# A change to a kernel

A Trainium2 kernel in raw Bass. Each change is traced through the code before it is run; then its result is given, and at the end why.

## The inputs

From the reference program:

~~~python
D_MODEL = 1024
BATCH = 1
SEQ = 128
DEPTH = 2
DEC_BATCH = 1
DEC_SEQ = 512
PAST_LEN = 128
GRID_W = 64
N_EVEN = (DEPTH + 1) // 2
N_ODD = DEPTH // 2
HA_HEADS = 4
HA_DK = 128
HA_DV = 128
HA_W = HA_HEADS * HA_DK
CHUNK = 32
MLA_HEADS = 8
MLA_DN = 64
MLA_DR = 32
MLA_DV = 64
MLA_Q_RANK = 384
MLA_KV_RANK = 256
ROPE_BASE = 10000.0
Q_BLOCK = 128
AB_IN = 5 * HA_W + MLA_Q_RANK + MLA_KV_RANK + MLA_DR
AB_OUT = HA_HEADS * HA_DV + MLA_HEADS * MLA_DV
AB_SPLITS = (HA_W, 2 * HA_W, 3 * HA_W, 4 * HA_W, 5 * HA_W, 5 * HA_W + MLA_Q_RANK, 5 * HA_W + MLA_Q_RANK + MLA_KV_RANK)
SC_W = 512
SC_K = 3
CF_W = 512
CF_K = 31
CD_IN = 3 * SC_W + 2 * CF_W
CD_OUT = SC_W + CF_W
CD_SPLITS = (SC_W, 2 * SC_W, 3 * SC_W, 3 * SC_W + CF_W)
N_GROUPS = 4
EXP_PER_GROUP = 8
N_EXPERTS = N_GROUPS * EXP_PER_GROUP
EXP_FF = 128
TOP_K = 2
ALPHA = (2.0 * DEPTH) ** 0.25
BETA = (8.0 * DEPTH) ** -0.25
LN_EPS = 1e-5
RMS_EPS = 1e-6
F32 = jnp.float32
~~~

The reference program's inputs, by name, type and shape:

~~~text
x_prompt: float32 [1, 128, 1024]
x_sample: float32 [1, 512, 1024]
state_hgrn_fwd: float32 [1, 1, 4, 128, 128]
state_hgrn_bwd: float32 [1, 1, 4, 128, 128]
cache_mla_ckv: float32 [1, 1, 128, 256]
cache_mla_krope: float32 [1, 1, 128, 32]
c: float32 [1, 1024]
c_ctx: float32 [1024]
mod_w: float32 [2, 1024, 6144]
mod_b: float32 [2, 6144]
ln_g: float32 [2, 2, 1024]
ln_b: float32 [2, 2, 1024]
ab_w_in: float32 [1, 1024, 3232]
ab_w_out: float32 [1, 1024, 1024]
hgrn_lb_logits: float32 [2, 2, 512]
hgrn_norm_g: float32 [1, 128]
mla_q_norm_g: float32 [1, 384]
mla_w_uq: float32 [1, 384, 768]
mla_kv_norm_g: float32 [1, 256]
mla_w_ukv: float32 [1, 256, 1024]
cd_w_in: float32 [1, 1024, 2560]
cd_w_out: float32 [1, 1024, 1024]
sc_conv_w: float32 [1, 3, 512]
cf_conv_w: float32 [1, 31, 512]
cf_conv_b: float32 [1, 512]
cf_ln_g: float32 [1, 512]
cf_ln_b: float32 [1, 512]
moe_w_group: float32 [2, 1024, 4]
moe_w_expert: float32 [2, 1024, 32]
moe_w_gate: float32 [2, 32, 1024, 128]
moe_w_up: float32 [2, 32, 1024, 128]
moe_w_down: float32 [2, 32, 128, 1024]
~~~

## The kernel

This version passes the check below. Parts that the changes do not touch are left out, as marked.

~~~python
import concourse.bass as bass
from concourse import mybir
from contextlib import ExitStack
import numpy as np
D = 1024
KD = D // 128
NT = 5
NLAT = 512
NTOK = 640
CH = 32
HA, DK = 4, 128
MH, DN, DR, DV = 8, 64, 32, 64
QR, KVR = 384, 256
# ... lines 14 to 16 left out
LN_EPS, RMS_EPS = 1e-5, 1e-6
# ... lines 18 to 22 left out
NOROW = 8192.0
SL = 64
NEXTRA = 4 * (((2 * NTOK) // (SL + 1) + 3) // 4)
# ... lines 26 to 35 stand in the diff
    COFF[_n] = (_at, _at + _w)
    _at += _w
NCONST = _at
def constants():
    c = np.zeros((128, NCONST), np.float32)
# ... lines 41 to 52 left out
    perm = np.zeros((32, 32))
# ... lines 54 to 92 left out
def psum_groups():
    g = [("vec",)]
    for l in range(2):
# ... lines 96 to 105 stand in the diff
            for n, (h, t) in enumerate(steps):
                if h + 1 < MH and t == 0:
                    g += [("k", h + 1), ("q", h + 1)]
# ... lines 109 to 140 left out
def build(nc, A, O):
# ... lines 142 to 147 left out
    with ctx:
        def sb(name, shape, dt=f32):
            return ctx.enter_context(nc.sbuf_tensor(name, shape, dt))
        def sem(name):
            return ctx.enter_context(nc.semaphore(name))
        C = sb("consts", [128, NCONST])
        X = sb("x_tm", [128, NT, D])
        HT = sb("h_cm", [128, KD, NTOK])
        OT = sb("mix_cm", [128, KD, NTOK])
        W = sb("weights", [128, 3 * 4096])
# ... lines 158 to 162 left out
        MC = sb("mod_cols", [128, 2, 2, KD, 2])
        CT = sb("c_cm", [128, KD, 32])
        MBC = sb("mod_bias_cols", [128, 32])
        VC = sb("vectors_cm", [128, 43])
# ... lines 167 to 170 left out
        SS = sb("square_sums", [128, NT, 2])
        GF = sb("slots_of_tokens_f", [128, 2, NT])
        RR = sb("rms_scale", [128, NT, 2])
        MXS = sb("softmax_max", [128, 3, 2])
        SUM = sb("softmax_sum", [128, 3, 2])
        DEC = sb("chunk_decay", [128, 2, 20])
        ZERO = sb("zero_state", [128, 128])
        HSS = sb("head_square_sums", [128, 2, 10])
        ST6 = sb("ln_stats", [128, 2, 2, 6])
        MV = sb("ln_mean_var", [128, 2, 2])
# ... lines 181 to 186 stand in the diff
        RS = sb("router_small", [128, 10, 8])
        O4 = sb("group_onehot", [128, NT, 4])
# ... lines 189 to 195 left out
        PS = ctx.enter_context(nc.psum_tensor("ps", [128, 4, 1024], f32))
        def const(name, rows=slice(0, 128)):
            a, b = COFF[name]
            return C[rows, a:b]
        ident = const("ident")
        HD = nc.dram_tensor("h_rows", [NTOK, D], f32).ap()
        MODD = nc.dram_tensor("mod_rows", [2, 2, 6 * D], f32).ap()
# ... lines 203 to 215 stand in the diff
                                                 sem("h_exp"), sem("h_mul"))
        h_vm, h_s0, d_state = sem("h_vm"), sem("h_s0"), sem("d_state")
        o_gate = sem("o_gate")
        o_var, o_sd, o_ready = sem("o_var"), sem("o_sd"), sem("o_ready")
        ln_var, ln_sd, x_ready, h_ready = sem("ln_var"), sem("ln_sd"), sem("x_ready"), sem("h_ready")
        d_ln = sem("d_ln")
        d_mr, d_g1, d_r = [sem(f"d_mr{i}") for i in range(2)], sem("d_g1"), sem("d_r")
        tap_diag = sem("tap_diag")
        d_hst = [sem(f"d_hst{i}") for i in range(2)]
        d_wr = sem("d_wr")
        rt_hot, d_lnb, wr_folded, rows_ready = sem("rt_hot"), sem("d_lnb"), sem("wr_folded"), sem("rows_ready")
        rt_exp_in, rt_exp, rt_mask, rt_ready = sem("rt_exp_in"), sem("rt_exp"), sem("rt_mask"), sem("rt_ready")
        d_y = [sem(f"d_y{t}") for t in range(NT)]
        pair_diag, eps_ready, mod_folded, h_half, row_mean, row_var = (sem("pair_diag"), sem("eps_ready"), sem("mod_folded"), sem("h_half"),
                                                           sem("row_mean"), sem("row_var"))
        ln_shift, ln_normed = sem("ln_shift_ready"), sem("ln_normed")
# ... lines 232 to 241 left out
        def ps(*name):
            return PS[:, GROUP[name] % 4, :]
        def open_group(pe, *name):
            n = GROUP[name]
            if n >= 4:
                pe.wait_ge(slot_free[n % 4], n // 4)
        def close_group(ins, *name):
            ins.then_inc(slot_full[GROUP[name] % 4], 1)
        def filled(eng, *name):
            eng.wait_ge(slot_full[GROUP[name] % 4], GROUP[name] // 4 + 1)
        def release(ins, *name):
            ins.then_inc(slot_free[GROUP[name] % 4], 1)
        def emptied(eng, *name):
            eng.wait_ge(slot_free[GROUP[name] % 4], GROUP[name] // 4 + 1)
# ... lines 256 to 263 left out
        def at_least(eng, which, value):
            if not isinstance(value, int) or value > 0:
                eng.wait_ge(which, value)
        MB = [C[0:2, COFF["cos"][0]:COFF["cos"][1]], C[0:2, COFF["sin"][0]:COFF["sin"][1]], MB2[:, :]]
        V1, V2, V3 = GR[0:96, 0:128], GR[0:43, 128:256], GR[0:124, 256:384]
        def z(a, n):
            return Z[:, a:a + n]
        CQ = z(0, 3360).rearrange("p (t c) -> p t c", t=NT)
        CQT = z(3360, 1920).rearrange("p (r t) -> p r t", r=3)
        CKVT = z(5280, 1536).rearrange("p (r t) -> p r t", r=2)
        VT = z(6816, 3072).rearrange("p (t c) -> p t c", t=6)
        KT = z(9888, 1536).rearrange("p (b t) -> p b t", b=2)
        QT = z(11424, 1280).rearrange("p (b t) -> p b t", b=2)
# ... lines 277 to 282 stand in the diff
        OTF = OT[:, :, :].rearrange("p a b -> p (a b)")
        OB = OTF[:, 0:2560].rearrange("p (t c) -> p t c", t=NT)
        HQ = z(0, 2560).rearrange("p (h t) -> p h t", h=4)
        HF = [z(2560 + 2560 * d, 2560).rearrange("p (h t) -> p h t", h=4) for d in range(2)]
        HV = z(7680, 2560).rearrange("p (t c) -> p t c", t=NT)
# ... lines 288 to 309 left out
        XG = z(10240, 2048).rearrange("p (b d) -> p b d", b=2)
# ... lines 311 to 332 left out
        CXP = z(2560, 4 * CXW).rearrange("p (j t) -> p j t", j=4)
        UP = z(5300, 4 * CXW).rearrange("p (j t) -> p j t", j=4)
# ... lines 335 to 338 left out
        def state_before(i, n, step, hh):
            if step:
                return ST[:, i % 2, hh, step - 1, :]
            if n == 0:
# ... lines 343 to 362 stand in the diff
        def proj_item(name, s, last, w, a, b):
# ... lines 364 to 376 stand in the diff
        for c in range(4, 11):
            mod_item(0, c, 2)
# ... lines 379 to 384 left out
        for c in range(12):
            mod_item(1, c, (c + 2) % 3)
        for c in range(2):
# ... lines 388 to 394 stand in the diff
            proj_item(("wo", 1, c), (c + 2) % 3, ("y", 1, 4), A["cd_w_out"][0], c * 512, c * 512 + 512)
        LAST_IN_SLOT1 = list(in_slot)
        def rows_stored(l, c):
            return sum(1 for k in range(12 * l + c + 1) if k % 2 == c % 2 and k % 12 >= 4)
        def weights(pe, *name):
            it = WITEM[name]
            pe.wait_ge(w_full[it["slot"]], it["value"])
            return slot3(it["slot"])
        NP0 = NE // 2
        EXPERT_AT = [[(W, 0), (W, 3072)], [(W, 6144), (W, 9216)],
                     [(HTF, 0), (HTF, 3072)], [(Z, 1024), (OTF, 0)]]
        def expert_gu(p, i):
            words, at = EXPERT_AT[p][i]
            return words[:, at:at + 2048]
        def expert_down(p, i):
            words, at = EXPERT_AT[p][i]
            if p == 2 and i == 1:
                return z(0, 1024)
            return words[:, at + 2048:at + 3072]
# ... lines 414 to 420 stand in the diff
                if last[0] != "mod":
                    filled(sp, *last)
# ... lines 423 to 426 left out
                else:
                    emptied(sp, "modr", l, c)
                    sp.dma_start(MODD[l, :, c * 512:c * 512 + 512], MR[0:2, c % 2, :]).then_inc(d_mr[c % 2], 16)
            def load_rows(l, idx, dst, done):
                sp.dma_start(dst, MODD[l, :, idx * D:(idx + 1) * D].partition_broadcast(128)).then_inc(done, 16)
            def load_item(n):
# ... lines 433 to 435 left out
                for dst, src in it["parts"]:
                    sp.dma_start(dst, src).then_inc(w_full[it["slot"]], 16)
            def load_expert(l, e, p, i, first, second):
# ... lines 439 to 447 left out
                sp.dma_start(expert_gu(p, i)[:, 0:1024], g).then_inc(m[f"{first}{p}"], 16)
                sp.dma_start(expert_gu(p, i)[:, 1024:2048], u).then_inc(m[f"{first}{p}"], 16)
                sp.dma_start(expert_down(p, i), dn).then_inc(m[f"{second}{p}"], 16)
            for l in range(2):
# ... lines 452 to 465 stand in the diff
                    retire(LAST_IN_SLOT0[1])
                    for i in range(2):
                        sp.wait_ge(d_mr[i], 16 * 8)
                    filled(sp, "ho", 3, 4)
                    load_rows(0, 2, G1, d_g1)
                else:
                    retire(LAST_IN_SLOT1[1])
                    sp.wait_ge(cd_out, 4)
                    sp.wait_ge(cd_out_v, 1)
# ... lines 475 to 500 left out
                for t in range(NT):
                    for k in range(2):
                        sp.dma_start(YB[k][:, t, :], YD[k * NTOK + t * 128:k * NTOK + (t + 1) * 128, :]).then_inc(d_y[t], 16)
            for t in range(NT):
                sp.wait_ge(x_ready, 15 + t + 1)
                dst = O["y_sample"][0, t * 128:(t + 1) * 128, :] if t < 4 else O["y_prompt"][0]
                sp.dma_start(dst, X[:, t, :]).then_inc(d_out, 16)
            sp.wait_ge(d_out, 16 * NT)
        @block.gpsimd
        def _(pool):
            steps = [0]
            def chain(ins):
                steps[0] += 1
                ins.then_inc(pool_step, 1)
                pool.wait_ge(pool_step, steps[0])
            pool.dma_start(V2[16:19, :], A["mla_q_norm_g"][0].rearrange("(k p) -> k p", p=128)).then_inc(d_vec, 16)
            pool.dma_start(V2[19:23, :], A["cf_conv_b"][0].rearrange("(k p) -> k p", p=128)).then_inc(d_vec, 16)
            pool.dma_start(V2[23:27, :], A["cf_ln_g"][0].rearrange("(k p) -> k p", p=128)).then_inc(d_vec, 16)
# ... lines 519 to 528 stand in the diff
            nc.gpsimd.memset(VM[:, :, :, :, :], 0.0).then_inc(h_zero, 1)
            nc.gpsimd.memset(SC[:, :, :, :, :], 0.0).then_inc(h_zero, 1)
# ... lines 531 to 535 left out
            for u in range(4):
# ... lines 537 to 540 left out
                for n in range(NT):
# ... lines 542 to 545 left out
                    for j in range(4):
                        r = slice(32 * j, 32 * j + 32)
                        src = HV[r, t, 256 * hp:256 * hp + 256].rearrange("p (h v) -> p h v", h=2)
                        nc.gpsimd.tensor_copy(VM[r, i % 2, :, j, :], src).then_inc(h_vm, 1)
                emptied(pool, "hd", u, 4)
                pool.dma_start(state_out[d][2 * hp:2 * hp + 2].rearrange("h k v -> k h v"),
                               CAR[:, (5 * u + 4) % 3, :, :]).then_inc(d_state, 16)
# ... lines 553 to 559 stand in the diff
                    pool.wait_ge(o_gate, 1)
            filled(pool, "ho", 3, 4)
            pool.dma_start(X[:, 0:4, :], A["x_sample"][0].rearrange("(t p) d -> p t d", p=128)).then_inc(d_xr, 16)
            pool.dma_start(X[:, 4, :], A["x_prompt"][0]).then_inc(d_xr, 16)
            for l in range(2):
                m = MS[l]
                if l == 1:
                    pool.wait_ge(x_ready, 10)
                    for i in range(4 * PE_TAPS):
                        j, k = i // PE_TAPS, CFK - PE_TAPS + i % PE_TAPS
                        nc.gpsimd.tensor_scalar(DG[i], ident, CW[:, 4 * k + j:4 * k + j + 1], None, ALU.mult).then_inc(tap_diag, 1)
# ... lines 571 to 645 left out
                if l == 0:
                    pool.wait_ge(d_lnb, 32)
                    filled(pool, "xT", 1, 4)
                    for t in range(NT):
                        chain(nc.gpsimd.tensor_tensor(X[:, t, :], X[:, t, :], LNR[:, 0, :], ALU.mult))
                        nc.gpsimd.tensor_tensor(X[:, t, :], X[:, t, :], LNR[:, 1, :], ALU.add).then_inc(x_ready, 1)
# ... lines 652 to 654 left out
        def _(act):
            steps = [0]
            def chain(ins):
                steps[0] += 1
# ... lines 659 to 675 stand in the diff
            act.dma_start(V3[:, :], A["cf_conv_w"][0].rearrange("t (k p) -> (t k) p", p=128)).then_inc(d_vec_a, 16)
            act.dma_start(V1[16:48, :], A["mod_b"][:, 0:2048].rearrange("l (r p) -> l r p", p=128)).then_inc(d_vec_a, 16)
            for i, (a, b) in enumerate(((0, 1), (0, 0), (1, 0))):
                act.dma_start(V1[48 + 16 * i:56 + 16 * i, :], A["ln_g"][a, b].rearrange("(k p) -> k p", p=128)).then_inc(d_vec_a, 16)
                act.dma_start(V1[56 + 16 * i:64 + 16 * i, :], A["ln_b"][a, b].rearrange("(k p) -> k p", p=128)).then_inc(d_vec_a, 16)
            act.wait_ge(d_vec_a, 16 * 11)
# ... lines 682 to 684 left out
            def h_evac1(t):
                g = 0 if t < 4 else 1
                filled(act, "xT", 1, t)
                for k in range(KD if t < 4 else 4):
# ... lines 689 to 710 stand in the diff
                release(A_(KT[0:64, b, :], ps("k", h)[0:64, 0:768], ACT.Copy), "k", h)
                filled(act, "q", h)
                ins = A_(QT[0:96, b, :], ps("q", h)[0:96, 0:640], ACT.Copy)
# ... lines 714 to 716 left out
            for h in range(MH):
                for t in range(NT):
# ... lines 719 to 725 left out
                    release(A_(PB[:, b, 0:nk], ps("s", h, t)[:, 0:nk], ACT.Exp, bias=MXS[:, b3, 1:2], scale=SCALE,
                               accum_out=SUM[:, b3, 0:1]), "s", h, t)
# ... lines 728 to 747 left out
            for u in range(4):
# ... lines 749 to 761 left out
                for n in range(NT):
# ... lines 763 to 768 left out
                    if u == 3 and n == 2:
                        act.wait_ge(o_var, 1)
                        A_(HSS[:, 0, :], HSS[:, 0, :], ACT.Sqrt).then_inc(o_sd, 1)
# ... lines 772 to 775 left out
                if d == 0:
                    filled(act, "ho", u, 4)
                    release(A_(HO[:, 4, 256 * hp:256 * hp + 256], ps("ho", u, 4)[:, 0:256], ACT.Copy), "ho", u, 4)
            act.wait_ge(o_var, 2)
            A_(HSS[:, 1, :], HSS[:, 1, :], ACT.Sqrt).then_inc(o_sd, 1)
            act.wait_ge(d_state, 64)
# ... lines 782 to 788 stand in the diff
                A_(RSD[:, b, 0:1], MV[:, b, 1:2], ACT.Sqrt, bias=EPS[:, :]).then_inc(ln_sd, 1)
                act.wait_ge(ln_shift, q + 1)
                A_(X[:, t, :], ZT[:, b, :], ACT.Identity, bias=NB[:, b:b + 1], scale=RSD[:, b, 1:2]).then_inc(ln_normed, 1)
            for l in range(2):
                m = MS[l]
                if l == 1:
                    act.wait_ge(cd_pad, 6)
                    for c in CD_ORDER:
                        f = ACT.Sigmoid if c == 4 else ACT.Copy
                        for j in range(4):
                            filled(act, "cd", c, j)
                            src = ps("cd", c, j)
# ... lines 801 to 815 left out
                    for j in range(4):
                        act.wait_ge(cd_u, j + 1)
                        A_(OT[:, 4 + j, 0:512], CO[:, j, 0:512], ACT.Silu, bias=VC[:, 27 + j:28 + j], scale=VC[:, 23 + j:24 + j])
                        A_(OT[:, 4 + j, 512:640], CO[:, j, 527:655], ACT.Silu, bias=VC[:, 27 + j:28 + j],
                           scale=VC[:, 23 + j:24 + j]).then_inc(cd_out, 1)
# ... lines 821 to 866 left out
        def _(dve):
            steps = [0]
            V = nc.vector
            def chain(ins):
                steps[0] += 1
                ins.then_inc(vec_step, 1)
                dve.wait_ge(vec_step, steps[0])
# ... lines 874 to 881 left out
                release(V.tensor_copy(MR[:, c % 2, :], ps("mod", l, c)[:, 0:512]), "mod", l, c)
            def mod_sum(l, c):
                filled(dve, "modr", l, c)
                s = WITEM[("mod", l, c)]["slot"]
                dve.wait_ge(w_full[s], WITEM[("mod", l, c)]["value"])
                release(V.scalar_tensor_tensor(out=MR[0:2, c % 2, :], in0=ps("modr", l, c)[0:2, 0:512],
                                               scalar=float(c // 2 == 4), in1=MB[s], op0=ALU.add, op1=ALU.add), "modr", l, c)
            def mod_columns(l, c):
                filled(dve, "modb", l, c)
                i, half = c // 2, c % 2
                src = ps("modb", l, c)[:, 0:8].rearrange("p (k g) -> p k g", g=2)
                at = 16 * l + 8 * i + 4 * half
                bias = MBC[:, at:at + 4].unsqueeze(2).to_broadcast([128, 4, 2])
                release(V.scalar_tensor_tensor(out=MC[:, l, i, 4 * half:4 * half + 4, :], in0=src, scalar=float(i), in1=bias,
# ... lines 896 to 911 stand in the diff
            dve.wait_ge(vec_step, steps[0])
# ... lines 913 to 918 stand in the diff
            release(ins, "vec")
            chain(V.tensor_tensor(LBS[:, 2, :], VC[:, 0:8], VC[:, 8:16], ALU.max))
            chain(V.tensor_tensor(LBS[:, 0, :], VC[:, 0:8], LBS[:, 2, :], ALU.subtract))
            V.tensor_tensor(LBS[:, 1, :], VC[:, 8:16], LBS[:, 2, :], ALU.subtract).then_inc(lb_exp_in, 1)
# ... lines 923 to 927 left out
            dve.wait_ge(d_const, 16)
            for k in range(2):
                for t in range(NT):
                    ins = V.tensor_scalar(PAY[:, k, t:t + 1], const("pidx"), 128.0 * t + k * NTOK + 1.0, None, ALU.add)
# ... lines 932 to 957 stand in the diff
            chain(V.tensor_tensor(ROT2[rp, :], KRS[rp, :], cosr, ALU.mult))
            emptied(dve, "krP")
# ... lines 960 to 965 stand in the diff
                release(V.tensor_tensor(ROT1[rp, :], ps("qP", h)[rp, 0:512], sinr, ALU.mult), "qP", h)
                emptied(dve, "q", h)
                chain(V.tensor_tensor(ROT2[rp, :], QT[rp, b, 0:512], cosr, ALU.mult))
                emptied(dve, "qP", h)
                V.tensor_tensor(QT[rp, b, 0:512], ROT1[rp, :], ROT2[rp, :], ALU.add).then_inc(q_rot, 1)
# ... lines 971 to 1016 left out
            def head_norm_scale(hp):
# ... lines 1018 to 1020 left out
                scale = HSS[:, hp, :].rearrange("p (t h) -> p t h", t=NT).unsqueeze(3).to_broadcast([128, NT, 2, 128])
# ... lines 1022 to 1124 left out
            def gated_convolutions():
# ... lines 1126 to 1133 left out
                for k in range(CFK - PE_TAPS):
                    for j in range(4):
                        src = UP[:, j, k:k + 655]
# ... lines 1137 to 1147 left out
                for k in range(SCK):
                    for j in range(4):
                        for t0, p0, w in segs:
                            src = CXP[:, j, p0 + k - 1:p0 + k - 1 + w]
# ... lines 1152 to 1180 left out
            for l in range(2):
# ... lines 1182 to 1234 left out
                        release(V.tensor_copy(LGBIAS, ps("bias", l, 0)[:, 0:72].rearrange("p (g n) -> p g n", g=2)), "bias", l, 0)
# ... lines 1236 to 1280 left out
                chain(V.tensor_tensor_scan(XE[:, 0:32], const("ones")[:, 0:32], NXB[:, 0:32], 0.0, ALU.mult, ALU.add))
                chain(V.scalar_tensor_tensor(out=XB[:, 0:32], in0=XE[:, 0:32], scalar=float(SL), in1=const("extra_slot"), op0=ALU.mult, op1=ALU.add))
# ... lines 1283 to 1386 left out
                if l == 0:
# ... lines 1388 to 1397 left out
                        ins = V.tensor_scalar(HT[:, k, 512:640], ps("xT", 1, 4)[:, k * 128:k * 128 + 128],
                                              MC[:, 1, 1, k, 1:2], MC[:, 1, 0, k, 1:2], ALU.mult, ALU.add)
                    ins.then_inc(h_half, 1)
# ... lines 1401 to 1409 left out
        def _(pe):
            T = nc.tensor
# ... lines 1412 to 1418 stand in the diff
                                   start=(k < 4), stop=(k >= 4))
                close_group(ins, "mod", l, c)
            def mod_turn(l, c):
                emptied(pe, "mod", l, c)
                open_group(pe, "modb", l, c)
                for b in range(4):
                    ins = T.matmul(ps("modb", l, c)[:, 2 * b:2 * b + 2], MR[:, c % 2, b * 128:b * 128 + 128],
                                   const("sel"), start=True, stop=True)
                close_group(ins, "modb", l, c)
            def mod_add(l, c):
                emptied(pe, "mod", l, c)
                open_group(pe, "modr", l, c)
                close_group(T.matmul(ps("modr", l, c)[0:2, 0:512], const("sel"), MR[:, c % 2, :], start=True, stop=True),
# ... lines 1432 to 1445 stand in the diff
                for k in range(2):
                    for b in range(2):
# ... lines 1448 to 1455 left out
                    ins = T.transpose(ps("xT", 1, t)[:, k * 128:k * 128 + 128], X[:, t, k * 128:k * 128 + 128], ident)
# ... lines 1457 to 1464 left out
            def project_cm(name, w, col):
                open_group(pe, *name)
# ... lines 1467 to 1473 stand in the diff
                close_group(ins, *name)
            def project_tm(name, src, t, parts):
                open_group(pe, *name)
                for at, w in parts:
# ... lines 1478 to 1483 left out
            pe.wait_ge(d_const, 16)
            pe.wait_ge(d_vec, 16 * 5)
            pe.wait_ge(d_vec_a, 16 * 11)
            pe.wait_ge(c_silu, 1)
            v = ps("vec")
            T.matmul(v[:, 192:288], V1[:, :], C[0:96, 0:96], start=True, stop=True)
            T.matmul(v[:, 16:59], V2[:, :], C[0:43, 0:43], start=True, stop=True)
            close_group(T.matmul(v[:, 64:188], V3[:, :], C[0:124, 0:124], start=True, stop=True), "vec")
# ... lines 1492 to 1538 stand in the diff
                    for r in range(2):
                        ins = T.matmul(ps("k", h)[0:64, a:b], ukv[:, r, h * 128:h * 128 + 64], CKVT[:, r, a:b],
                                       start=(r == 0), stop=(r == 1))
                close_group(ins, "k", h)
# ... lines 1543 to 1666 left out
            for l in range(2):
# ... lines 1668 to 1691 left out
                                ins = T.matmul(ps(name)[:, b * 512:b * 512 + 328], const("ones")[:, 0:128], src[:, j, b * 328:b * 328 + 328],
                                               start=(j == 0), stop=(j == 3))
# ... lines 1694 to 1713 left out
                            ins = T.matmul(ps("bias", l, t)[:, 0:72].rearrange("p (g n) -> p g n", g=2), const("ones")[:, 0:128],
                                           WBX[:, :, k, :], start=(k == 0), stop=(k == KD - 1))
# ... lines 1716 to 1747 left out
                def turn(n0, g0, u):
# ... lines 1749 to 1751 left out
                    rows = XG[:, u % 2, :].rearrange("s (p k) -> s k p", k=KD)
# ... lines 1753 to 1755 left out
                def gate_up(n0, u, at_pair):
# ... lines 1757 to 1759 left out
                    for k in range(KD):
                        for i in range(2):
                            w = expert_gu(at_pair(u), i).rearrange("p (g k f) -> p k g f", g=2, k=KD)
                            at = k * 128 + SL * i
# ... lines 1764 to 1811 left out
    arrays, A, O = {}, {}, {}
# ... lines 1813 to 1822 left out
~~~

## The check

Each version is built for the chip and then run in the instruction-level simulator with its race detector on. The run must end, and the outputs must be finite and agree with the reference within bounds. A version can fail by a data race, a semaphore race, a deadlock, NaN or inf, wrong values, a read of memory that it has not written, or a refusal by the build. The simulator fills memory that was never written with NaN and refuses most reads of bytes that still belong to an earlier tile. The race detector takes semaphore waits and drains, with what follows from them, as order. Queue order serves between TensorE's matmuls and transposes, except in the row-tile case below; on another engine it does not order a compute instruction's write after an earlier compute instruction's read, whatever the distance. It also counts as data races, when nothing orders them, two engines on one PSUM bank and 32-partition quadrant, reads included; two matmuls from different row tiles of one tiling mode into one bank and quadrant; and two Pool instructions in which different Q7 cores both read or both write the same 16 partitions, the cores being counted from each operand's start partition. A wait on an engine's compute instruction covers its earlier compute instructions. Most reads of SBUF or PSUM bytes last written under another tensor's name are refused, padding included.

## Change 1, to the kernel above

~~~diff
--- before.py
+++ after.py
@@ -26,10 +26,11 @@
 NPAIR = (NE + NEXTRA) // 2
 NCOL = NPAIR + 2
 MAGIC = 12582912.0
-CONST_COLS = [("ident", 128), ("mask_f", 128), ("mask_b", 128), ("tri", 128), ("ones", 192), ("iota", 128),
-              ("scan", 640), ("perm", 32), ("cos", 512), ("sin", 512),
-              ("sel", 2), ("pidx", 1), ("first_slot", 32), ("extra_slot", 32), ("block_part", 32),
+CONST_COLS = [("ident", 128), ("sel", 2), ("pidx", 1), ("mask_f", 128), ("mask_b", 128), ("tri", 128), ("ones", 192),
+              ("iota", 128), ("scan", 640), ("perm", 32), ("cos", 512), ("sin", 512),
+              ("first_slot", 32), ("extra_slot", 32), ("block_part", 32),
               ("pair_id", NCOL), ("iota_h", 128), ("scan_g", 20), ("scan_t", 160), ("quads", NEXTRA // 4)]
+NFIRST = 131
 COFF = {}
 _at = 0
 for _n, _w in CONST_COLS:
@@ -96,10 +97,15 @@
         if l == 0:
             g += [(kind, 0, c) for kind, c in FIRST_MODS]
         if l == 0:
-            g += [("xT", 0, k) for k in range(KD)]
-            g += [("cq", t) for t in range(NT)]
-            g += [("cqT", r) for r in range(3)] + [("ckvT", r) for r in range(2)] + [("krT",), ("krP",)]
-            g += [("v", t) for t in range(6)]
+            g += [("xT", 0, 0), ("xT", 0, 1)]
+            for t in range(NT):
+                g.append(("cq", t))
+                if t + 2 < NT:
+                    g.append(("xT", 0, t + 2))
+                g.append(("nT", t - 1 if t else NT))
+                if t:
+                    g.append(("v", t - 2 if t > 1 else 4))
+            g += [("krP",), ("v", 3), ("nT", 4), ("v", 5)]
             g += [("k", 0), ("q", 0), ("qP", 0)]
             steps = [(h, t) for h in range(MH) for t in range(NT)]
             g.append(("s",) + steps[0])
@@ -181,6 +187,7 @@
         RSD = sb("ln_rstd", [128, 2, 2])
         NB = sb("ln_shift", [128, 2])
         EPS = sb("ln_eps", [128, 1])
+        EPSR = sb("rms_eps", [128, 1])
         RSUM = sb("row_sums", [128, 2])
         LGB = sb("ln_affine_cols", [128, 3, 2, KD])
         WR = sb("router_w", [128, KD, 36])
@@ -203,13 +210,14 @@
         YD = nc.dram_tensor("expert_rows", [2 * NTOK, D], f32).ap()
         slot_full = [sem(f"slot_full{i}") for i in range(4)]
         slot_free = [sem(f"slot_free{i}") for i in range(4)]
-        w_full = [sem(f"w_full{i}") for i in range(3)]
+        w_full = [sem(f"w_full{i}") for i in range(4)]
         vec_step, act_step, pool_step = sem("vec_step"), sem("act_step"), sem("pool_step")
         d_vec_a = sem("d_vec_a")
-        d_const, d_vec, d_x, d_rows = sem("d_const"), sem("d_vec"), sem("d_x"), sem("d_rows")
+        d_const, d_const_b, d_vec, d_rows = sem("d_const"), sem("d_const_b"), sem("d_vec"), sem("d_rows")
+        d_x = [sem(f"d_x{i}") for i in range(2)]
         d_cache, d_kv_out, d_xr = sem("d_cache"), sem("d_kv_out"), sem("d_xr")
         c_silu, lb_exp_in, lb_exp = sem("c_silu"), sem("lb_exp_in"), sem("lb_exp")
-        sq_ready, rms_in, rms_sd, norm_ready = sem("sq_ready"), sem("rms_in"), sem("rms_sd"), sem("norm_ready")
+        rms_sd, norm_ready, cq_turned = sem("rms_sd"), sem("norm_ready"), sem("cq_turned")
         kr_ready, q_rot = sem("kr_ready"), sem("q_rot")
         max_ready = sem("max_ready")
         h_zero, h_f, h_l, h_arg, h_exp, h_mul = (sem("h_zero"), sem("h_f"), sem("h_l"), sem("h_arg"),
@@ -277,6 +285,7 @@
         KRS, ROT1, ROT2 = z(12704, 512), z(13216, 512), z(13728, 512)
         CC = z(14240, 288)
         CKG = z(14528, KVR)
+        CQG = z(14784, QR)
         LNF = LNR[:, :, :].rearrange("p a b -> p (a b)")
         PB = LNF[:, 0:1280].rearrange("p (b t) -> p b t", b=2)
         PTS = GR[:, 0:1280].rearrange("p (b t) -> p b t", b=2)
@@ -343,20 +352,20 @@
                 return S0B[:, hh, :]
             return ZERO[:, :] if n == 4 else CAR[:, (i - 1) % 3, hh, :]
         def slot3(s):
-            return W[:, 4096 * s:4096 * (s + 1)]
+            return W[:, 4096 * s:4096 * (s + 1)] if s < 3 else OTF[:, 0:4608]
         def col_chunk(w, a, b):
             return w.rearrange("(k p) n -> p k n", p=128)[:, :, a:b]
         WITEM = {}
         items = []
-        in_slot = [None, None, None]
-        words_in = [0, 0, 0]
+        in_slot = [None, None, None, None]
+        words_in = [0, 0, 0, 0]
         def item(name, s, last, parts):
             words_in[s] += 16 * len(parts)
             WITEM[name] = {"slot": s, "value": words_in[s], "parts": parts, "last": last, "before": in_slot[s]}
             in_slot[s] = name
             items.append(name)
         def mod_item(l, c, s):
-            parts = [(slot3(s).rearrange("p (k n) -> p k n", k=8), col_chunk(A["mod_w"][l], c * 512, c * 512 + 512))]
+            parts = [(slot3(s)[:, 0:4096].rearrange("p (k n) -> p k n", k=8), col_chunk(A["mod_w"][l], c * 512, c * 512 + 512))]
             if c >= 4:
                 parts.append((MB[s], A["mod_b"][l, c * 512:c * 512 + 512].partition_broadcast(2)))
             item(("mod", l, c), s, ("mod", l, c), parts)
@@ -364,13 +373,13 @@
             n = b - a
             item(name, s, last, [(slot3(s)[:, 0:8 * n].rearrange("p (k n) -> p k n", k=8), col_chunk(w, a, b))])
         for c in range(4):
-            mod_item(0, c, c % 3)
+            mod_item(0, c, c)
         w_in = A["ab_w_in"][0]
         proj_item(("cqa",), 1, ("cq", 4), w_in, 2560, 3072)
         proj_item(("cqb",), 2, ("cq", 4), w_in, 3072, AB_IN)
         item(("uq",), 0, ("q", 7), [(slot3(0)[:, 0:2304].rearrange("p (k n) -> p k n", k=3),
                                      A["mla_w_uq"][0].rearrange("(k p) n -> p k n", p=128))])
-        item(("ukv",), 1, ("k", 7), [(slot3(1)[:, 0:2048].rearrange("p (k n) -> p k n", k=2),
+        item(("ukv",), 3, ("k", 7), [(slot3(3)[:, 2560:4608].rearrange("p (k n) -> p k n", k=2),
                                       A["mla_w_ukv"][0].rearrange("(k p) n -> p k n", p=128))])
         def hq_item(c, s):
             proj_item(("hq", c), s, ("hq", c, 3), w_in, c * 512, c * 512 + 512)
@@ -388,7 +397,7 @@
             proj_item(("wo", 0, c), (c + 2) % 3, ("y", 0, 4), A["ab_w_out"][0], c * 512, c * 512 + 512)
         N_ITEMS0 = len(items)
         LAST_IN_SLOT0 = list(in_slot)
-        in_slot[:] = [None, None, None]
+        in_slot[:] = [None, None, None, None]
         for n, c in enumerate(CD_ORDER):
             proj_item(("cd", c), n % 3, ("cd", c, 3), A["cd_w_in"][0], c * 512, c * 512 + 512)
         for c in range(2):
@@ -414,7 +423,7 @@
         block = ctx.enter_context(nc.Block())
         @block.sync
         def _(sp):
-            sp.dma_start(C[:, :], A["consts"]).then_inc(d_const, 16)
+            sp.dma_start(C[:, 0:NFIRST], A["consts"][:, 0:NFIRST]).then_inc(d_const, 16)
             xs = A["x_sample"][0].rearrange("(t p) d -> p t d", p=128)
             def retire(name):
                 last = WITEM[name]["last"]
@@ -452,14 +461,13 @@
                 m = MS[l]
                 lo, hi = (0, N_ITEMS0) if l == 0 else (N_ITEMS0, len(items))
                 for n in range(lo, hi):
-                    if n == 1:
-                        sp.wait_ge(d_vec, 16 * 5)
-                        sp.wait_ge(d_vec_a, 16 * 11)
-                        sp.wait_ge(d_const, 16)
                     load_item(n)
-                    if n == 2:
-                        sp.dma_start(X[:, 0:4, :], xs).then_inc(d_x, 16)
-                        sp.dma_start(X[:, 4, :], A["x_prompt"][0]).then_inc(d_x, 16)
+                    if n == 3:
+                        sp.dma_start(X[:, 0, :], xs[:, 0, :]).then_inc(d_x[0], 16)
+                    if n == 5:
+                        sp.dma_start(X[:, 1:4, :], xs[:, 1:4, :]).then_inc(d_x[1], 16)
+                        sp.dma_start(X[:, 4, :], A["x_prompt"][0]).then_inc(d_x[1], 16)
+                        sp.dma_start(C[:, NFIRST:NCONST], A["consts"][:, NFIRST:NCONST]).then_inc(d_const_b, 16)
                     if n == N_ITEMS0 + 2:
                         load_rows(1, 2, G1, d_g1)
                 if l == 0:
@@ -519,10 +527,11 @@
             pool.dma_start(V2[27:31, :], A["cf_ln_b"][0].rearrange("(k p) -> k p", p=128)).then_inc(d_vec, 16)
             pool.dma_start(V2[31:43, :], A["sc_conv_w"][0].rearrange("t (k p) -> (t k) p", p=128)).then_inc(d_vec, 16)
             pool.dma_start(CKG[:, :], A["mla_kv_norm_g"][0].partition_broadcast(128)).then_inc(d_rows, 16)
+            pool.dma_start(CQG[:, :], A["mla_q_norm_g"][0].partition_broadcast(128)).then_inc(d_rows, 16)
             pool.dma_start(HNG[:, :], A["hgrn_norm_g"][0].partition_broadcast(128)).then_inc(d_rows, 16)
             pool.dma_start(CC[:, 0:KVR], A["cache_mla_ckv"][0, 0]).then_inc(d_cache, 16)
             pool.dma_start(CC[:, KVR:288], A["cache_mla_krope"][0, 0]).then_inc(d_cache, 16)
-            pool.wait_ge(norm_ready, 1)
+            pool.wait_ge(norm_ready, NT)
             pool.dma_start(O["new_ckv"][0, 0], CQ[:, 4, QR:QR + KVR]).then_inc(d_kv_out, 16)
             pool.dma_start(O["new_kr"][0, 0], CQ[:, 4, QR + KVR:672]).then_inc(d_kv_out, 16)
             filled(pool, "obT", 3)
@@ -553,7 +562,7 @@
                 if u == 0:
                     for t in range(NT):
                         emptied(pool, "hv", 1, t)
-                    pool.wait_ge(d_rows, 32)
+                    pool.wait_ge(d_rows, 48)
                     HG3 = z(10240, 2560).rearrange("p (g v) -> p g v", v=128)
                     nc.gpsimd.tensor_tensor(HG3, HG3, HNG[:, :].unsqueeze(1).to_broadcast([128, 20, 128]),
                                             ALU.mult).then_inc(o_gate, 1)
@@ -659,17 +668,28 @@
                 ins.then_inc(act_step, 1)
                 act.wait_ge(act_step, steps[0])
             A_ = nc.scalar.activation
-            def h_evac0():
-                l = 0
-                for c in range(4):
-                    emptied(act, "modb", l, c)
-                shift, scale = MC[:, l, 0], MC[:, l, 1]
-                for k in range(0, KD, 2):
-                    filled(act, "xT", l, k)
-                    A_(HT[:, k, 0:512], ps("xT", l, k)[:, 0:512], ACT.Identity,
-                       bias=shift[:, k, 0:1], scale=scale[:, k, 0:1])
-                    release(A_(HT[:, k, 512:640], ps("xT", l, k)[:, 512:640], ACT.Identity,
-                               bias=shift[:, k, 1:2], scale=scale[:, k, 1:2]), "xT", l, k)
+            def h_evac0(t):
+                g = 0 if t < 4 else 1
+                filled(act, "xT", 0, t)
+                for k in range(4):
+                    ins = A_(HT[:, k, t * 128:t * 128 + 128], ps("xT", 0, t)[:, k * 128:k * 128 + 128], ACT.Identity,
+                             bias=MC[:, 0, 0, k, g:g + 1], scale=MC[:, 0, 1, k, g:g + 1])
+                release(ins, "xT", 0, t)
+            def turned_rows(t):
+                filled(act, "nT", t)
+                src = ps("nT", t)
+                at = t * 128 if t < 4 else 640 if t == 4 else 512
+                A_(CKVT[:, :, at:at + 128], src[:, 512:768].rearrange("p (r c) -> p r c", r=2), ACT.Copy)
+                rows = src[64:96, 768:896]
+                if t < 4:
+                    ins = A_(KRS[64:96, at:at + 128], rows, ACT.Copy)
+                else:
+                    A_(KT[64:96, 0, at:at + 128], rows, ACT.Copy)
+                    ins = A_(KT[64:96, 1, at:at + 128], rows, ACT.Copy)
+                release(ins, "nT", t)
+            def values(kb):
+                filled(act, "v", kb)
+                release(A_(VT[:, kb, :], ps("v", kb)[:, 0:512], ACT.Copy), "v", kb)
             act.dma_start(V1[0:8, :], A["c"][0].rearrange("(k p) -> k p", p=128)).then_inc(d_vec_a, 16)
             act.dma_start(V1[8:16, :], A["c_ctx"].rearrange("(k p) -> k p", p=128)).then_inc(d_vec_a, 16)
             act.dma_start(V2[0:16, :], A["hgrn_lb_logits"].rearrange("r d (h p) -> (r d h) p", p=128)).then_inc(d_vec_a, 16)
@@ -689,22 +709,27 @@
                     ins = A_(HT[:, k, t * 128:t * 128 + 128], ps("xT", 1, t)[:, k * 128:k * 128 + 128], ACT.Identity,
                              bias=MC[:, 1, 0, k, g:g + 1], scale=MC[:, 1, 1, k, g:g + 1])
                 release(ins, "xT", 1, t)
-            h_evac0()
+            for c in range(4):
+                emptied(act, "modb", 0, c)
+            act.wait_ge(eps_ready, 2)
+            h_evac0(0)
+            h_evac0(1)
             for t in range(NT):
                 filled(act, "cq", t)
                 release(A_(CQ[:, t, :], ps("cq", t)[:, 0:672], ACT.Copy), "cq", t)
-            for t in range(NT):
                 emptied(act, "cq", t)
-                A_(z(6816 + 640 * t, QR), CQ[:, t, 0:QR], ACT.Square, accum_out=SS[:, t, 0:1])
-                A_(z(6816 + 640 * t + QR, KVR), CQ[:, t, QR:QR + KVR], ACT.Square, accum_out=SS[:, t, 1:2]).then_inc(sq_ready, 1)
-            act.wait_ge(rms_in, 1)
-            A_(RR[:, :, :], RR[:, :, :], ACT.Sqrt).then_inc(rms_sd, 1)
-            for r in range(2):
-                filled(act, "ckvT", r)
-                release(A_(CKVT[:, r, :], ps("ckvT", r)[:, 0:768], ACT.Copy), "ckvT", r)
-            for t in range(6):
-                filled(act, "v", t)
-                release(A_(VT[:, t, :], ps("v", t)[:, 0:512], ACT.Copy), "v", t)
+                A_(LNF[:, 0:QR], CQ[:, t, 0:QR], ACT.Square, accum_out=SS[:, t, 0:1])
+                chain(A_(LNF[:, QR:QR + KVR], CQ[:, t, QR:QR + KVR], ACT.Square, accum_out=SS[:, t, 1:2]))
+                A_(RR[:, t, 0:1], SS[:, t, 0:1], ACT.Sqrt, bias=EPSR[:, :], scale=1.0 / QR)
+                A_(RR[:, t, 1:2], SS[:, t, 1:2], ACT.Sqrt, bias=EPSR[:, :], scale=1.0 / KVR).then_inc(rms_sd, 1)
+                if t + 2 < NT:
+                    h_evac0(t + 2)
+                turned_rows(t - 1 if t else NT)
+                if t:
+                    values(t - 2 if t > 1 else 4)
+            values(3)
+            turned_rows(4)
+            values(5)
             def kq_evac(h):
                 b = h % 2
                 filled(act, "k", h)
@@ -782,7 +807,7 @@
             for j in range(4):
                 filled(act, "oaT", j)
                 release(A_(OT[:, j, :], ps("oaT", j)[:, 0:640], ACT.Copy), "oaT", j)
-            act.wait_ge(eps_ready, 1)
+            act.wait_ge(eps_ready, 2)
             def ln_scale(q, t):
                 b = q % 2
                 act.wait_ge(ln_var, q + 1)
@@ -896,16 +921,17 @@
                                                op0=ALU.add, op1=ALU.add), "modb", l, c)
             def drain_mod(kind, l, c):
                 {"mod": mod_row, "modb": mod_columns, "modr": mod_sum}[kind](l, c)
-            def h_evac0():
-                l = 0
-                for c in range(4):
-                    emptied(dve, "modb", l, c)
-                for k in range(1, KD, 2):
-                    filled(dve, "xT", l, k)
-                    for g, (a, b) in enumerate(((0, 512), (512, 640))):
-                        ins = V.tensor_scalar(HT[:, k, a:b], ps("xT", l, k)[:, a:b], MC[:, l, 1, k, g:g + 1],
-                                              MC[:, l, 0, k, g:g + 1], ALU.mult, ALU.add)
-                    release(ins, "xT", l, k)
+            def h_evac0(t):
+                g = 0 if t < 4 else 1
+                filled(dve, "xT", 0, t)
+                for k in range(4, KD):
+                    ins = V.tensor_scalar(HT[:, k, t * 128:t * 128 + 128], ps("xT", 0, t)[:, k * 128:k * 128 + 128],
+                                          MC[:, 0, 1, k, g:g + 1], MC[:, 0, 0, k, g:g + 1], ALU.mult, ALU.add)
+                ins.then_inc(h_half, 1)
+            def turned_queries(t):
+                filled(dve, "nT", t)
+                V.tensor_copy(CQT[:, :, t * 128:t * 128 + 128],
+                              ps("nT", t)[:, 0:QR].rearrange("p (r c) -> p r c", r=3)).then_inc(cq_turned, 1)
             V.memset(CT[:, :, :], 0.0).then_inc(vec_step, 1)
             steps[0] += 1
             filled(dve, "vec")
@@ -913,6 +939,7 @@
             chain(V.tensor_copy(CT[:, :, 0:2], ps("vec")[:, 192:208].rearrange("p (g k) -> p k g", g=2)))
             chain(V.tensor_copy(MBC[:, :], ps("vec")[:, 208:240]))
             chain(V.tensor_copy(LGB[:, :, :, :].rearrange("p s a k -> p (s a k)"), ps("vec")[:, 240:288]))
+            V.memset(EPSR[:, :], RMS_EPS).then_inc(eps_ready, 1)
             V.memset(EPS[:, :], LN_EPS).then_inc(eps_ready, 1)
             chain(V.tensor_copy(VC[:, :], ps("vec")[:, 16:59]))
             ins = V.tensor_copy(CW[:, :], ps("vec")[:, 64:188])
@@ -932,26 +959,26 @@
             chain(ins)
             for kind, c in FIRST_MODS:
                 drain_mod(kind, 0, c)
-            h_evac0()
-            dve.wait_ge(sq_ready, NT)
-            chain(V.tensor_scalar(RR[:, :, 0:1], SS[:, :, 0:1], 1.0 / QR, RMS_EPS, ALU.mult, ALU.add))
-            V.tensor_scalar(RR[:, :, 1:2], SS[:, :, 1:2], 1.0 / KVR, RMS_EPS, ALU.mult, ALU.add).then_inc(rms_in, 1)
-            dve.wait_ge(rms_sd, 1)
-            chain(V.reciprocal(RR[:, :, :], RR[:, :, :]))
-            dve.wait_ge(d_rows, 32)
-            for t in (4, 0, 1, 2, 3):
-                V.tensor_scalar(CQ[:, t, 0:QR], CQ[:, t, 0:QR], RR[:, t, 0:1], None, ALU.mult)
+            for c in range(4):
+                emptied(dve, "modb", 0, c)
+            h_evac0(0)
+            h_evac0(1)
+            dve.wait_ge(d_rows, 48)
+            for t in range(NT):
+                if t:
+                    turned_queries(t - 1)
+                dve.wait_ge(rms_sd, t + 1)
+                chain(V.reciprocal(RR[:, t, :], RR[:, t, :]))
+                V.scalar_tensor_tensor(out=CQ[:, t, 0:QR], in0=CQ[:, t, 0:QR], scalar=RR[:, t, 0:1], in1=CQG[:, :],
+                                       op0=ALU.mult, op1=ALU.mult)
                 V.scalar_tensor_tensor(out=CQ[:, t, QR:QR + KVR], in0=CQ[:, t, QR:QR + KVR], scalar=RR[:, t, 1:2],
                                        in1=CKG[:, :], op0=ALU.mult, op1=ALU.mult).then_inc(norm_ready, 1)
-            for r in range(3):
-                filled(dve, "cqT", r)
-                release(V.tensor_scalar(CQT[:, r, :], ps("cqT", r)[:, 0:640], VC[:, 16 + r:17 + r], None, ALU.mult), "cqT", r)
-            filled(dve, "krT")
+                if t + 2 < NT:
+                    h_evac0(t + 2)
             rp = slice(64, 96)
-            chain(V.tensor_copy(KT[rp, 0, 512:768], ps("krT")[rp, 512:768]))
-            chain(V.tensor_copy(KT[rp, 1, 512:768], ps("krT")[rp, 512:768]))
-            release(V.tensor_copy(KRS[rp, :], ps("krT")[rp, 0:512]), "krT")
-            emptied(dve, "krT")
+            dve.wait_ge(d_const_b, 16)
+            for t in range(4):
+                emptied(dve, "nT", t)
             cosr, sinr = const("cos", rp), const("sin", rp)
             filled(dve, "krP")
             release(V.tensor_tensor(ROT1[rp, :], ps("krP")[rp, 0:512], sinr, ALU.mult), "krP")
@@ -960,6 +987,7 @@
             V.tensor_tensor(KT[rp, 0, 0:512], ROT1[rp, :], ROT2[rp, :], ALU.add).then_inc(kr_ready, 1)
             V.tensor_tensor(KT[rp, 1, 0:512], ROT1[rp, :], ROT2[rp, :], ALU.add).then_inc(kr_ready, 1)
             dve.wait_ge(kr_ready, 2)
+            turned_queries(4)
             def rotate_q(h):
                 b = h % 2
                 filled(dve, "qP", h)
@@ -1412,7 +1440,7 @@
             def mod_product(l, c):
                 weights(pe, "mod", l, c)
                 open_group(pe, "mod", l, c)
-                w = slot3(WITEM[("mod", l, c)]["slot"]).rearrange("p (k n) -> p k n", k=8)
+                w = slot3(WITEM[("mod", l, c)]["slot"])[:, 0:4096].rearrange("p (k n) -> p k n", k=8)
                 for k in range(KD):
                     j = k % 4
                     ins = T.matmul(ps("mod", l, c)[32 * j:32 * j + 32, 0:512], CT[:, k, :], w[:, k, :],
@@ -1432,14 +1460,27 @@
                             "modr", l, c)
             def side(kind, l, c):
                 {"mod": mod_product, "modb": mod_turn, "modr": mod_add}[kind](l, c)
-            def x_transposes0():
+            def x_turn0(t):
+                pe.wait_ge(d_x[0 if t == 0 else 1], 16 if t == 0 else 32)
+                open_group(pe, "xT", 0, t)
                 for k in range(KD):
-                    open_group(pe, "xT", 0, k)
-                    for t in range(NT):
-                        ins = T.transpose(ps("xT", 0, k)[:, t * 128:t * 128 + 128], X[:, t, k * 128:k * 128 + 128], ident)
-                    close_group(ins, "xT", 0, k)
-                for k in range(KD):
-                    emptied(pe, "xT", 0, k)
+                    ins = T.transpose(ps("xT", 0, t)[:, k * 128:k * 128 + 128], X[:, t, k * 128:k * 128 + 128], ident)
+                close_group(ins, "xT", 0, t)
+            def turn_normed(t):
+                if t < NT:
+                    pe.wait_ge(norm_ready, t + 1)
+                    at_least(pe, cq_turned, t)
+                    src = CQ[:, t, :]
+                else:
+                    pe.wait_ge(d_cache, 32)
+                open_group(pe, "nT", t)
+                if t < NT:
+                    for r in range(3):
+                        T.transpose(ps("nT", t)[:, r * 128:r * 128 + 128], src[:, r * 128:r * 128 + 128], ident)
+                rows = CQ[:, t, QR:672] if t < NT else CC
+                for r in range(2):
+                    T.transpose(ps("nT", t)[:, 512 + r * 128:640 + r * 128], rows[:, r * 128:r * 128 + 128], ident)
+                close_group(T.matmul(ps("nT", t)[64:96, 768:896], rows[:, KVR:288], ident, start=True, stop=True), "nT", t)
             def mixed_sum(l, t):
                 pe.wait_ge(d_y[t], 32 * (l + 1))
                 open_group(pe, "ys", l, t)
@@ -1467,7 +1508,7 @@
                 for a, b in ((0, 512), (512, 640)):
                     if b == 640 and name[0] == "cd":
                         emptied(pe, "xT", 1, 4)
-                        pe.wait_ge(h_half, 1)
+                        pe.wait_ge(h_half, NT + 1)
                     for k in range(KD):
                         ins = T.matmul(ps(*name)[:, a:b], w[:, k, col:col + 128], HT[:, k, a:b],
                                        start=(k == 0), stop=(k == KD - 1))
@@ -1492,47 +1533,41 @@
             emptied(pe, "vec")
             for kind, c in FIRST_MODS:
                 side(kind, 0, c)
-            pe.wait_ge(d_x, 32)
-            x_transposes0()
+            x_turn0(0)
+            x_turn0(1)
             wa, wb = w8(weights(pe, "cqa")), w8(weights(pe, "cqb"), AB_IN - 3072)
+            uq = slot3(WITEM[("uq",)]["slot"])[:, 0:2304].rearrange("p (k n) -> p k n", k=3)
+            ukv = slot3(WITEM[("ukv",)]["slot"])[:, 2560:4608].rearrange("p (k n) -> p k n", k=2)
+            wv = ukv.rearrange("p k (h c) -> p k h c", h=8)[:, :, :, 64:128]
+            def value_rows(kb):
+                emptied(pe, "nT", kb if kb < 4 else 5 if kb == 4 else 4)
+                if kb != 4:
+                    pe.wait_ge(cq_turned, kb + 1 if kb < 4 else NT)
+                open_group(pe, "v", kb)
+                for r in range(2):
+                    ins = T.matmul(ps("v", kb)[:, 0:512].rearrange("p (h c) -> p h c", h=8),
+                                   CKVT[:, r, kb * 128:kb * 128 + 128], wv[:, r], start=(r == 0), stop=(r == 1))
+                close_group(ins, "v", kb)
             for t in range(NT):
+                emptied(pe, "xT", 0, t)
+                pe.wait_ge(h_half, t + 1)
                 project_tm(("cq", t), HT, t, [(0, wa), (512, wb)])
-            pe.wait_ge(norm_ready, NT)
-            pe.wait_ge(d_cache, 32)
-            for r in range(3):
-                open_group(pe, "cqT", r)
-                for t in range(NT):
-                    ins = T.transpose(ps("cqT", r)[:, t * 128:t * 128 + 128], CQ[:, t, r * 128:r * 128 + 128], ident)
-                close_group(ins, "cqT", r)
-            for r in range(2):
-                open_group(pe, "ckvT", r)
-                srcs = [CQ[:, t, QR + r * 128:QR + r * 128 + 128] for t in range(4)]
-                srcs += [CC[:, r * 128:r * 128 + 128], CQ[:, 4, QR + r * 128:QR + r * 128 + 128]]
-                for t, src in enumerate(srcs):
-                    ins = T.transpose(ps("ckvT", r)[:, t * 128:t * 128 + 128], src, ident)
-                close_group(ins, "ckvT", r)
-            open_group(pe, "krT")
-            srcs = [CQ[:, t, 640:672] for t in range(4)] + [CC[:, KVR:288], CQ[:, 4, 640:672]]
-            for t, src in enumerate(srcs):
-                ins = T.matmul(ps("krT")[64:96, t * 128:t * 128 + 128], src, ident, start=True, stop=True)
-            close_group(ins, "krT")
+                if t + 2 < NT:
+                    x_turn0(t + 2)
+                turn_normed(t - 1 if t else NT)
+                if t == 1:
+                    weights(pe, "ukv")
+                    weights(pe, "uq")
+                if t:
+                    value_rows(t - 2 if t > 1 else 4)
             perm = const("perm", slice(64, 96))
-            emptied(pe, "krT")
+            pe.wait_ge(d_const_b, 16)
+            emptied(pe, "nT", 3)
             open_group(pe, "krP")
             close_group(T.matmul(ps("krP")[64:96, 0:512], perm, KRS[64:96, :], start=True, stop=True), "krP")
-            uq = weights(pe, "uq")[:, 0:2304].rearrange("p (k n) -> p k n", k=3)
-            ukv = weights(pe, "ukv")[:, 0:2048].rearrange("p (k n) -> p k n", k=2)
-            for r in range(2):
-                emptied(pe, "ckvT", r)
-            wv = ukv.rearrange("p k (h c) -> p k h c", h=8)[:, :, :, 64:128]
-            for t in range(6):
-                open_group(pe, "v", t)
-                for r in range(2):
-                    ins = T.matmul(ps("v", t)[:, 0:512].rearrange("p (h c) -> p h c", h=8),
-                                   CKVT[:, r, t * 128:t * 128 + 128], wv[:, r], start=(r == 0), stop=(r == 1))
-                close_group(ins, "v", t)
-            for r in range(3):
-                emptied(pe, "cqT", r)
+            value_rows(3)
+            turn_normed(4)
+            value_rows(5)
             def keys_queries(h):
                 open_group(pe, "k", h)
                 for a, b in ((0, 512), (512, 768)):
~~~

### Trace

1. Hunks in order.
- Constants: reordered; `NFIRST = 131` splits the load.
- `psum_groups`: `xT`, `cq`, `nT`, `v` and `krP` are interleaved over four two-bank PSUM slots.
- `EPSR` is a new SBUF [128,1].
- Semaphores: a fourth `w_full`; `d_const_b`, a split `d_x`, `cq_turned`; `sq_ready` and `rms_in` are removed.
- `CQG` is new at Z 14784..15168.
- Weight slot 3 lies in OTF words 0..4608; `mod 3` and `ukv` use it.
- SP: loads of x and constants are moved, and the early waits are dropped.
- Pool: loads `CQG`; `d_rows` goes to 48 and `norm_ready` to NT.
- ACT: `h_evac0(t)`, `turned_rows`, `values`, and per-tile RMS.
- DVE: `h_evac0(t)` with `h_half`, `turned_queries`, and per-tile norms.
- PE: `x_turn0`, `turn_normed`, `value_rows`; the `cd` wait becomes `NT + 1`.

2. Constants. ident 128 + sel 2 + pidx 1 = 131, so the first load covers them exactly. DVE reads `pidx` after `d_const` 16. `cos`, `sin` and `perm` are read after `d_const_b` 16 on DVE and on PE. The C[0:96, 0:96] operands still fall in ident. This split closes for the printed readers; the contents of FIRST_MODS are left out.

3. Weight slot 3. `mod 3` has 4096 words and `ukv` occupies 2560..4608, which is 2 × 1024 words. `item` records `before` as `("mod", 0, 3)`. `load_item`'s first lines are left out, though `retire` waits on the last user. `OB` takes OTF 0:2560, which is disjoint from `ukv`. No overlap appears in the printed lines.

4. RMS chain. `EPSR` is memset with one `eps_ready` increment and `EPS` with the second; ACT waits for 2. The squares write LNF 0:640, and `chain` on the second square covers the first before SS is read and before the next tile rewrites LNF. The variance SS/QR + eps goes through Sqrt. DVE then waits `rms_sd` t + 1 and takes the reciprocal under `chain`. `CQG` is covered by `d_rows` 48 (three DMAs of 16). This part is ordered.

5. Order of groups against PE's issue. With xT0 at position p: xT1 p+1, cq0 p+2, xT2 p+3, nT5 p+4, cq1 p+5, xT3 p+6, nT0 p+7, v4 p+8, cq2 p+9, xT4 p+10, nT1 p+11, v0 p+12, cq3 p+13, nT2 p+14, v1 p+15, cq4 p+16, nT3 p+17, v2 p+18, krP p+19, v3 p+20, nT4 p+21, v5 p+22. PE opens them in the same order, so the counts match if each group is released once. xT and nT are released once, by ACT.

6. Who else reads an xT group? DVE does: `for k in range(4, KD)` reads columns 512..1023, the slot's second bank, and ends in `ins.then_inc(h_half, 1)`. That is no release. `open_group` therefore proves only ACT's reads finished, and DVE's reads need an `h_half` wait before the slot is reused.
- First trip: nT5 (p+4) reuses xT0's slot. PE passed `pe.wait_ge(h_half, t + 1)` with value 1 before cq0. Covered.
- cq1 (p+5) reuses xT1's slot, after `h_half` 2. Covered.
- nT0 (p+7) reuses xT2's slot. It is issued in PE's t = 1 trip, where `h_half` was waited only to 2. DVE's read of xT2 gives 3.

7. Does another wait supply that order? `turn_normed(0)` has `pe.wait_ge(norm_ready, 1)` and `at_least(pe, cq_turned, 0)`, the latter empty. DVE's t = 0 trip increments `norm_ready` on the last `scalar_tensor_tensor` and only afterwards runs `h_evac0(t + 2)`, that is `h_evac0(2)`. So `norm_ready` 1 comes before the xT2 read. `slot_free` comes from ACT's `h_evac0(2)`; ACT by then has waited for cq0, its own chain and `filled` xT2, none of which follows DVE's read. PE's t = 1 waits, xT1 emptied and the slot of cq0 freed for xT3, carry nothing later from DVE. `project_tm`'s body is partly left out, but its printed call names HT and weights only.

8. The overlap itself. nT0 transposes into 512:768 of all partitions, the same bank and columns that DVE reads for k = 4 and 5. Its matmul writes 768:896 on partitions 64..96. Nothing orders this PE write after the DVE read. It is a write after read on the same bytes and also a TensorE write against a VectorE read of one bank and quadrant, which the Trainium skill's page "PSUM — Partial Sum Buffer" says must be guarded by semaphore, because the chip does not arbitrate.

9. Later trips. xT4 (p+10) reuses xT3's slot in t = 2. PE has `h_half` 3 and `norm_ready` 1, while DVE's `h_evac0(3)` gives `h_half` 4 and follows `norm_ready` 2. Unordered again. nT2 (p+14) reuses xT4's slot in t = 3 with `h_half` 4 and `norm_ready` 3; `h_evac0(4)` gives 5 after `norm_ready` 3. A third case.

10. nT slots have the same double reader: DVE reads 0:384 in the first bank and ACT the second. nT0 is followed by nT1 (p+11), which waits `cq_turned` 1. nT1 is followed by v1 (p+15), and `value_rows(1)` waits `cq_turned` 2. nT2 is followed by v2 (p+18), which waits 3. nT3 is followed by nT4 (p+21), which waits 4. These are guarded, in contrast with xT. ACT and DVE stay in separate banks on both kinds of group.

11. Could it stop before that? PE's cq2 needs `h_half` 3, which DVE gives in its t = 0 trip, after `rms_sd` 1 from cq0. DVE's `turned_queries(0)` needs nT0, which needs `norm_ready` 1. At the tail, krP waits ACT's nT3 release, and `turned_queries(4)` follows the rotation while PE continues to nT4 on its own. No cycle appears.

12. Weighing: the schedule would usually give finite and perhaps right values, as DVE's xT2 read tends to come soon, but the missing edge exists on every schedule for an order-based detector. nT0 over xT2 is met first, then xT4 over xT3, then nT2 over xT4. The forecast is a data race in PSUM.

Verdict before the run: it fails with a data race (chance of passing: 6 in 100).

### Result

The version failed with a data race.

~~~text
PsumBankConflict: PSUM bank conflict (core 0): PE WRITE(ps) and the earlier DVE READ(ps) both use PSUM bank 1, partitions 0-31, and nothing orders them: the earlier instruction is DVE instruction #48 and engine PE is only synchronized with DVE instructions through #44.
Prior Instruction I-2830 : DVE TensorScalarPtr out=[dt.float32@h_cm_set+4736:[[5120, 128], [1, 128]]] in=[dt.float32@ps_set+896:[[4096, 128], [1, 128]], dt.float32@mod_cols_set+30:[[64, 128], [1, 1]], dt.float32@mod_cols_set+14:[[64, 128], [1, 1]]] op0=AluOpType.mult reverse0=False op1=AluOpType.add reverse1=False apply_transpose=False is_tensor_scalar_addr=False is_scalar_tensor_tensor=False is_tensor_tensor_scan=False negate_second_output=False  update:S[h_half]++1
Current Instruction I-5475 :  PE Matmult out=[dt.float32@ps_set+512:[[4096, 128], [1, 128]]] in=[dt.float32@consts_set:[[2968, 128], [1, 128]], dt.float32@scratch_set+384:[[15360, 128], [1, 128]]] start_tensor_calc=True stop_tensor_calc=True is_transpose=True tile_size=(128, 128) tile_position=(0, 0) 
~~~

## Trying a fix

Steps 6 to 9 found it. The PE write `ps_set+512` from `scratch_set+384` is `nT` 0; the DVE read `ps_set+896`, stored at `h_cm_set+4736`, is `xT` 2, k = 7. PE knows DVE only through #44, not #48, whose `h_half` increment is the third.

~~~diff
--- before.py
+++ after.py
@@ -1553,4 +1553,5 @@
                 pe.wait_ge(h_half, t + 1)
                 project_tm(("cq", t), HT, t, [(0, wa), (512, wb)])
+                pe.wait_ge(h_half, min(t + 2, NT))
                 if t + 2 < NT:
                     x_turn0(t + 2)
~~~

After `cq` 1, 2 and 3 PE now waits for `h_half` 3, 4 and 5, ahead of `nT` 0, `xT` 4 and `nT` 2, so all three reuses follow the DVE reads. Each count needs only groups PE has already issued, so no cycle appears. The cap at `NT` keeps the last trip satisfiable. The remaining risk is a second fault that this one hid, likely in left-out users of `CQG`'s words or of slot 3. Chance of passing: 80 in 100.

The patched version passed the check.

The run confirms that all three reuses are ordered and no deadlock follows; the patched version was not run on a chip. The patch cures the fault with slightly more order than needed: `xT` 3 now waits for `h_half` 3 although it reuses `cq` 0's slot, which DVE never reads. That overlap is given up; a wait at the start of `turn_normed`, plus one in `x_turn0` for `xT` 4, would spare it. The forecast's risk rested on left-out lines.

## Why change 1 failed

The deciding rule is that two engines on one PSUM bank and quadrant need an order, as the message and the skill's PSUM page say. In the kernel before the change one engine alone evacuated and released each layer-0 `xT` group, by the parity of k, so the slot's release covered every read.

A chip would be exposed too: the PSUM page says hardware does not arbitrate, raises `PSUM_COLLISION` and can return wrong read data. Whether the two would overlap in time was not run.

The trace in hindsight. The forecast was right, by the right cause. Steps 6 to 8 decided it, and they hold.

The result settles which pair is met first. The two further pairs of step 9 are not named by the message; the patched version orders both, and no run tested either alone. Step 3 rested on the left-out start of `load_item`, and step 7 on the partly left-out `project_tm`. The pass speaks for the absence of a deadlock, the question of step 11, in the patched version.

To carry over. When a change splits the evacuation of one PSUM group between two engines but only one signals the slot free, check for the next group on that slot that its first write is also ordered after the other engine's last read, by a wait on that read or through other waits, counting the semaphore value trip by trip.
